# A change to a kernel

A Trainium2 kernel in Tile. Each change is traced through the code before it is run; then its result is given, and at the end why.

## The inputs

From the reference program:

~~~python
D_MODEL = 1024
BATCH = 1
SEQ = 2048
DEPTH = 1
CHUNK = 64
Q_BLOCK = 128
N_MIXERS = 2
EPS = 1e-6
NEG_INF = -1e30
N_MEM = 256
MEM_HEADS = 4
MEM_HEAD_DIM = 64
MEM_WIDTH = MEM_HEADS * MEM_HEAD_DIM
POOL_WINDOWS = (2, 4, 8, 16)
POOL_GROUPS = len(POOL_WINDOWS)
POOL_GROUP_DIM = 192
POOL_WIDTH = POOL_GROUPS * POOL_GROUP_DIM
MLA_HEADS = 6
QK_NOPE = 128
QK_ROPE = 64
V_HEAD = 128
Q_LORA = 384
KV_LORA = 256
MLA_WIDTH = MLA_HEADS * V_HEAD
ROPE_THETA = 10000.0
MIX_WIDTH = POOL_WIDTH + MEM_WIDTH
POOL_IN = POOL_WIDTH + MEM_WIDTH + MIX_WIDTH
MLA_IN = Q_LORA + KV_LORA + QK_ROPE + MEM_WIDTH + MIX_WIDTH
N_POOL_LAYERS = (DEPTH + N_MIXERS - 1) // N_MIXERS
N_MLA_LAYERS = DEPTH // N_MIXERS
kernel_name = "hybrid_pool_mla_memory_trunk"
_drawn_inputs = setup_inputs
def setup_inputs(seed: int = 0) -> dict:
    key = jax.random.key(seed)
    ks = jax.random.split(key, 20)
    f32 = jnp.float32
    def nrm(k, shape, fan_in):
        return jax.random.normal(k, shape, f32) * (fan_in ** -0.5)
    def gain(k, shape):
        return 1.0 + 0.02 * jax.random.normal(k, shape, f32)
    x = jax.random.normal(ks[0], (BATCH, SEQ, D_MODEL), f32)
    mem = jax.random.normal(ks[1], (BATCH, N_MEM, D_MODEL), f32)
    start = jax.random.randint(ks[2], (BATCH, 1), 0, 4096, dtype=jnp.int32)
    positions = (start + jnp.arange(SEQ, dtype=jnp.int32)[None, :]).astype(jnp.int32)
    return {
        "x": x,
        "mem": mem,
        "positions": positions,
        "norm_g": gain(ks[3], (DEPTH, D_MODEL)),
        "mem_norm_g": gain(ks[4], (D_MODEL,)),
        "w_mem_kv": nrm(ks[5], (DEPTH, D_MODEL, 2 * MEM_WIDTH), D_MODEL),
        "w_out": nrm(ks[6], (DEPTH, MIX_WIDTH, D_MODEL), MIX_WIDTH),
        "pool_w_in": nrm(ks[7], (N_POOL_LAYERS, D_MODEL, POOL_IN), D_MODEL),
        "pool_w_group": nrm(ks[8], (N_POOL_LAYERS, POOL_GROUPS, POOL_GROUP_DIM, POOL_GROUP_DIM), POOL_GROUP_DIM),
        "pool_scale": gain(ks[9], (N_POOL_LAYERS, POOL_WIDTH)),
        "mla_w_in": nrm(ks[10], (N_MLA_LAYERS, D_MODEL, MLA_IN), D_MODEL),
        "mla_q_norm_g": gain(ks[11], (N_MLA_LAYERS, Q_LORA)),
        "mla_w_uq": nrm(ks[12], (N_MLA_LAYERS, Q_LORA, MLA_HEADS * (QK_NOPE + QK_ROPE)), Q_LORA),
        "mla_kv_norm_g": gain(ks[13], (N_MLA_LAYERS, KV_LORA)),
        "mla_w_ukv": nrm(ks[14], (N_MLA_LAYERS, KV_LORA, MLA_HEADS * (QK_NOPE + V_HEAD)), KV_LORA),
        "final_norm_g": gain(ks[15], (D_MODEL,)),
    }
def setup_inputs(seed=0):
    import zlib
    import numpy as np
    out = dict(_drawn_inputs(seed))
    spreads = {}
    factors = {'norm_g': 5.063, 'mem_norm_g': 27.433, 'pool_scale': 21.235, 'final_norm_g': 8.17}
    for name, (base, spread) in spreads.items():
        noise = np.random.default_rng([zlib.crc32(name.encode()), seed]).standard_normal(out[name].shape)
        drawn = base * np.exp(spread * noise) if base else spread * noise
        out[name] = __import__('jax').numpy.asarray(drawn.astype(out[name].dtype))
    for name, factor in factors.items():
        out[name] = (out[name] * factor).astype(out[name].dtype)
    return out
~~~

## The kernel

This version passes the check below. Lines that stand in the diff are not repeated here, as marked.

~~~python
from contextlib import ExitStack
import concourse.bass as bass
import concourse.tile as tile
from concourse import mybir
from concourse.masks import make_identity
from concourse._compat import with_exitstack
F32 = mybir.dt.float32
F32R = mybir.dt.float32r
BF16 = mybir.dt.bfloat16
AF = mybir.ActivationFunctionType
ALU = mybir.AluOpType
AX = mybir.AxisListType
P = 128
D = 1024
S = 2048
KT = D // P
KH = KT // 2
BT = 512
NB = S // BT
QT = BT // P
NMEM = 256
GD = 192
NJ = 6
WINDOWS = (2, 4, 8, 16)
HALO = 16
EPS = 1e-6
N = HALO + BT
def _cast(nc, eng, hi, src):
    if eng == "pool":
        return nc.gpsimd.tensor_scalar(hi, src, 1.0, 1.0, ALU.mult, ALU.mult)
    if eng == "act":
        return nc.scalar.copy(hi, src)
    return nc.vector.tensor_copy(hi, src)
def _split(nc, hi, lo, src, hi_eng, lo_eng="dve"):
    _cast(nc, hi_eng, hi, src)
    e = nc.gpsimd if lo_eng == "pool" else nc.vector
    return e.tensor_tensor(out=lo, in0=src, in1=hi.bitcast(F32), op=ALU.subtract)
def _mm3(nc, ps, ahi, alo, bhi, blo, start, stop, **kw):
    nc.tensor.matmul(ps, lhsT=ahi, rhs=bhi, start=start, stop=False, **kw)
    nc.tensor.matmul(ps, lhsT=ahi, rhs=blo, start=False, stop=False, **kw)
    nc.tensor.matmul(ps, lhsT=alo, rhs=bhi, start=False, stop=stop, **kw)
@with_exitstack
def trunk(ctx, tc, x, xT, mem, memT, norm_g, mem_norm_g, w_mem, w_out, w_in, w_uT, w_g, p_scale, final_g,
          cinv, out):
    nc = tc.nc
    sp = nc.sync
    pool = lambda name, bufs, **kw: ctx.enter_context(tc.tile_pool(name=name, bufs=bufs, **kw))
    const = pool("const", 1)
    sl = pool("sl", 1)
    raw = pool("raw", 4)
    st = pool("st", 2)
    ch = pool("ch", 4)
    zw = pool("zw", 4)
    up = pool("up", 2)
    sgp = pool("sgp", 2)
    att = pool("att", 2)
    small = pool("small", 4)
    ps_mm = pool("ps_mm", 4, space=bass.MemoryType.PSUM)
    ps_s = pool("ps_s", 2, space=bass.MemoryType.PSUM)
    ps_t = pool("ps_t", 2, space=bass.MemoryType.PSUM)
    dram = pool("dram", 1, space=bass.MemoryType.DRAM)
    def raw_tile(shape=(P, D)):
        return raw.tile(list(shape), F32, name="raw")
    def slot(n, shape=(P, KH, BT), dt=F32R):
        return sl.tile(list(shape), dt, name=f"x{n}")
    def zz(shape, dt=F32):
        n = 1
        for v in shape[1:]:
            n *= v
        t = zw.tile([P, HALO + D], dt, name="zz")[:, :n]
        if len(shape) == 3:
            t = t.rearrange("p (a b) -> p a b", a=shape[1])
        return t
    def long_tiles():
        return [att.tile([P, D], F32, name=n, **({} if n == "mq" else {"bufs": 1})) for n in ("mq", "mq", "pth", "ptl")]
    def sub(eng, o, a, b):
        return eng.tensor_tensor(out=o, in0=a, in1=b, op=ALU.subtract)
    def add(eng, o, a, b):
        return eng.tensor_tensor(out=o, in0=a, in1=b, op=ALU.add)
    zeros = up.tile([P, BT], F32, name="u")
# ... lines 81 to 101 stand in the diff
            if i % 2 == 0:
                t = slot(slots[i // 2], (P, 2, D), F32)
            rows.append(t[:, i % 2, :])
            how(out=rows[i], in_=x[b * BT + i * P:b * BT + (i + 1) * P, :])
        return rows
    def load_columns(b, slots):
        halves = [slot(n, dt=F32) for n in slots]
        for kh in range(2):
            for k in range(0, KH, 2):
                load(out=halves[kh][:, k:k + 2, :], in_=xT[b, :, kh * KH + k:kh * KH + k + 2, :])
        return halves
    def load_tile(w, how=sp.dma_start):
# ... lines 114 to 123 stand in the diff
        how(out=r2, in_=w2)
        return r1, r2
    gx = const.tile([P, KT], F32, name="gx")
    nc.scalar.dma_start(out=gx, in_=norm_g)
    gm = const.tile([P, KT], F32, name="gm")
    nc.scalar.dma_start(out=gm, in_=mem_norm_g)
    psc = const.tile([P, NJ], F32, name="psc")
    nc.scalar.dma_start(out=psc, in_=p_scale.rearrange("(j p) -> p j", p=P))
    ident = const.tile([P, P], F32, name="ident")
    make_identity(nc, ident)
    half = const.tile([P, QT], F32, name="half")
    nc.vector.memset(half, -0.5)
    halo = const.tile([P, NJ, HALO], F32, name="halo")
    nc.vector.memset(halo, 0.0)
    ci = const.tile([P, NJ, HALO], F32, name="ci")
    def rstd_of(ssq, n):
        v = small.tile([P, QT], F32, name="var")
        nc.vector.tensor_scalar(v[:, :n], ssq, 1.0 / D, EPS, ALU.mult, ALU.add)
# ... lines 142 to 156 stand in the diff
    def squares(rows):
        ss = small.tile([P, QT], F32, name="ss")
        for t in range(QT):
# ... lines 160 to 185 stand in the diff
            sp.dma_start(out=rb[a], in_=rows[a].rearrange("t p -> (t p)").rearrange("(o f) -> o f", o=1)
                         .broadcast_to([P, BT]))
        r = []
        for kk in (k, k + KH):
            rt = raw_tile((P, 2, BT))
            sp.dma_start(out=rt, in_=xT[2 * s:2 * s + 2, :, kk, :].rearrange("b p t -> p b t"))
            for a in range(2):
                nc.vector.scalar_tensor_tensor(out=rt[:, a, :], in0=rt[:, a, :], scalar=gx[:, kk:kk + 1],
                                               in1=rb[a], op0=ALU.mult, op1=ALU.mult)
            r.append(rt)
        t = raw_tile((P, 2, BT))
        t4 = rb[0]
        b11, b12, b21, b22 = r[0][:, 0, :], r[0][:, 1, :], r[1][:, 0, :], r[1][:, 1, :]
        t1, t2 = t[:, 0, :], t[:, 1, :]
        combine(b11, b12, b21, b22, t1, t2, t4)
        forms = {1: b11, 2: b21, 3: b22, 4: t4, 5: t1, 6: t2, 7: b12}
        for p, v in forms.items():
            if p in X:
                _split(nc, X[p][0][:, k, :], X[p][1][:, k, :], v, "act")
            else:
                nc.gpsimd.dma_start(out=xs_d[k, :, AT[p], :], in_=v)
    def x_slots(ps):
        return {p: tuple(slot(n) for n in PLACE[p]) for p in ps}
    def x_later(p):
        X = x_slots((p,))[p]
        for k in range(0, KH, 2):
            rt = zz((P, 2, BT))
            sp.dma_start(out=rt, in_=xs_d[k:k + 2, :, AT[p], :].rearrange("k p t -> p k t"))
            for kk in range(2):
                _split(nc, X[0][:, k + kk, :], X[1][:, k + kk, :], rt[:, kk, :], "act")
# ... lines 216 to 222 stand in the diff
            r = slice(64 * l, 64 * l + 64)
# ... lines 224 to 260 stand in the diff
                k = 4 * c + kk
                g = gm[:, k:k + 1]
                nc.scalar.mul(mh[c][:, kk, :], mt[:, kk, :], g)
                nc.vector.scalar_tensor_tensor(out=ml[c][:, kk, :], in0=mt[:, kk, :], scalar=g,
# ... lines 265 to 274 stand in the diff
                xh, xl = mh[k // 4][:, k % 4, :], ml[k // 4][:, k % 4, :]
                for p in range(2):
                    w = slice(p * P, (p + 1) * P)
                    _mm3(nc, pk[p], hi[:, w], lo[:, w], xh, xl, k == 0, k == KT - 1)
                for t in range(2):
# ... lines 280 to 288 stand in the diff
            kf = att.tile([P, NMEM], F32, name="pr")
            nc.vector.tensor_tensor(out=kf, in0=pk[p], in1=rmb, op=ALU.mult)
# ... lines 291 to 298 stand in the diff
            src = vf.rearrange("p (a h d) -> p a h d", a=2, h=2)
            for h in range(2):
                hi, lo = slice(64 * h, 64 * h + 64), slice(64 - 64 * h, 128 - 64 * h)
                _split(nc, vhl[:, t, :, h, hi], vhl[:, t, :, h, lo], src[:, :, h, :], "act")
    def chunk(src, hi_eng, shape=(P, BT), lo_eng="dve"):
        hi = ch.tile(list(shape), F32R, name="wh")
        lo = ch.tile(list(shape), F32R, name="wl")
        _split(nc, hi, lo, src, hi_eng, lo_eng)
        return hi, lo
    br_d = [dram.tile([NJ, P, 2, BT], F32, name=f"br_d{s}") for s in range(2)]
    g_d = [dram.tile([8, P, 2, BT], F32, name=f"g_d{s}") for s in range(2)]
    o_d = [dram.tile([2, P, 2, BT], F32, name=f"o_d{s}") for s in range(2)]
    q_d = [dram.tile([2, 2, P, 2, BT], F32, name=f"q_d{s}") for s in range(2)]
    def group(X, pair, take, between):
        r1, r2 = pair
        a11, a12, a21, a22 = r1[:, :KH], r1[:, KH:], r2[:, :KH], r2[:, KH:]
        s1, s2 = (st.tile([P, KH, P], F32, name="s") for _ in range(2))
        g = nc.vector
        add(g, s1, a21, a22)
        sub(g, s2, s1, a11)
        sub(g, a21, a11, a21)
        forms = {1: a11, 2: a12, 3: a12, 4: a22, 5: s1, 6: s2, 7: a21}
        bank = {}
        def product(p, onto=None):
            hi, lo = chunk(forms[p], "act", (P, KH, P))
            ps = bank[p] = bank[onto] if onto else ps_mm.tile([P, BT], F32, name="mm")
            for k in range(KH):
                _mm3(nc, ps, hi[:, k, :], lo[:, k, :], X[p][0][:, k, :], X[p][1][:, k, :], k == 0 and not onto,
                     k == KH - 1, skip_group_check=onto is not None)
            between()
            return ps
        p1 = product(1)
        u2 = up.tile([P, BT], F32, name="u")
# ... lines 332 to 374 stand in the diff
        return take
    def take_pool(s, j0):
        zs = {}
        left = {}
        def windows(j, z):
            g0, g1 = (P * j) // GD, (P * j + 64) // GD
            nc.gpsimd.tensor_copy(z[:, :HALO], halo[:, j, :])
            if s == 0:
                nc.gpsimd.tensor_copy(halo[:, j, :], z[:, D:])
            gates = []
            for a in range(2):
                gates.append(sgp.tile([P, BT], F32, name="sg"))
                sp.dma_start(out=gates[a], in_=g_d[s][j, :, a, :])
            prev, off, sums = z, 0, {}
            for g in range(g1 + 1):
                step = 1 << g
                cur = zz((P, HALO + D))
                rows = slice(0, P) if g <= g0 else slice(64, P)
                o = off + step
                for c0, c1 in ((o, N), (N, HALO + D)):
                    nc.gpsimd.tensor_tensor(out=cur[rows, c0:c1], in0=prev[rows, c0:c1],
                                            in1=prev[rows, c0 - step:c1 - step], op=ALU.add)
                prev, off = cur, o
                sums[g] = cur
            yt = sums[g1][:, HALO:]
            for g, rr in ([(g0, slice(0, P))] if g0 == g1 else [(g0, slice(0, 64)), (g1, slice(64, P))]):
                if s == 0:
                    e = small.tile([P, HALO], F32, name="edge")
                    nc.vector.tensor_tensor(out=e[rr], in0=sums[g][rr, HALO:2 * HALO], in1=ci[rr, j, :], op=ALU.mult)
                nc.vector.scalar_tensor_tensor(out=yt[rr], in0=sums[g][rr, HALO:], scalar=1.0 / WINDOWS[g],
                                               in1=z[rr, HALO:], op0=ALU.mult, op1=ALU.subtract)
                if s == 0:
                    nc.vector.tensor_tensor(out=yt[rr, :HALO], in0=e[rr], in1=z[rr, HALO:2 * HALO], op=ALU.subtract)
            for a in range(2):
                v = yt[:, a * BT:(a + 1) * BT]
# ... lines 410 to 416 stand in the diff
            v = zs[i][:, HALO + a * BT:HALO + (a + 1) * BT]
# ... lines 418 to 424 stand in the diff
        return take
    class Attention:
        def __init__(self, s):
            self.s = s
            self.probs, self.pts, self.mq = {}, {}, {}
            self.n = 0
        def where(self, i):
            ap, t = divmod(i, QT)
            return ap // 2, ap % 2, t
        def scores(self, i):
            a, p, t = self.where(i)
            if t == 0:
                mq = self.mq[a, p] = att.tile([P, 2, BT], F32R, name="mq")
                for h in range(2):
                    r, o = slice(64 * h, 64 * h + 64), slice(64 - 64 * h, 128 - 64 * h)
                    sp.dma_start(out=mq[r, h, :].bitcast(F32), in_=q_d[self.s][p, 0, r, a, :])
                    sp.dma_start(out=mq[o, h, :].bitcast(F32), in_=q_d[self.s][p, 1, r, a, :])
            mq = self.mq[a, p]
            ps = ps_s.tile([P, 2, NMEM], F32, name="sc")
            for h in range(2):
                c = slice(t * P, (t + 1) * P)
                nc.tensor.matmul(ps[:, h, :], lhsT=mq[:, h, c], rhs=khi[:, p, h, :], start=True, stop=False)
                nc.tensor.matmul(ps[:, h, :], lhsT=mq[:, h, c], rhs=klo[:, p, h, :], start=False, stop=True)
            nm = small.tile([P, 2], F32, name="nm")
            nc.vector.tensor_reduce(out=nm, in_=ps, axis=AX.X, op=ALU.max, negate=True)
            pr = att.tile([P, 2, NMEM], F32, name="pr")
            su = small.tile([P, 2], F32, name="su")
            for h in range(2):
                nc.scalar.activation(out=pr[:, h, :], in_=ps[:, h, :], func=AF.Exp, bias=nm[:, h:h + 1],
                                     accum_out=su[:, h:h + 1])
            rc = small.tile([P, 2], F32, name="rc")
            nc.vector.reciprocal(rc, su)
            for h in range(2):
                nc.scalar.mul(pr[:, h, :], pr[:, h, :], rc[:, h:h + 1])
            self.probs[i] = pr
        def transposes(self, i):
            u, v = divmod(i, 2)
            if v == 0:
                self.pts[u] = tuple(att.tile([P, 4, NMEM], F32R, name=n, bufs=1) for n in ("pth", "ptl"))
            pr = self.probs.pop(i)
            ps = ps_t.tile([P, 4, P], F32, name="pt")
            for h in range(2):
                for kt in range(2):
                    nc.tensor.transpose(ps[:, 2 * h + kt, :], pr[:, h, kt * P:(kt + 1) * P], ident)
            c = slice(v * P, (v + 1) * P)
            _split(nc, self.pts[u][0][:, :, c], self.pts[u][1][:, :, c], ps, "act")
        def mix(self, u):
            a, p, t = self.where(2 * u)
            th, tl = self.pts.pop(u)
            ps = ps_s.tile([P, 2, NMEM], F32, name="sc")
            for h in range(2):
                for kt in range(2):
                    n = 2 * h + kt
                    for part in (th, tl):
                        nc.tensor.matmul(ps[:, h, :], lhsT=vhl[:, kt, p, h, :], rhs=part[:, n, :],
                                         start=kt == 0 and part is th, stop=kt == 1 and part is tl)
            pm = att.tile([P, NMEM], F32, name="pr")
            for h in range(2):
                r, o = slice(64 * h, 64 * h + 64), slice(64 - 64 * h, 128 - 64 * h)
                nc.scalar.copy(pm[r], ps[o, h, :])
                nc.vector.tensor_tensor(out=pm[r], in0=ps[r, h, :], in1=pm[r], op=ALU.add)
            sp.dma_start(out=o_d[self.s][p, :, a, t * P:t * P + NMEM], in_=pm)
        def step(self):
            n = self.n
            self.n += 1
            if n < 16:
                self.scores(n)
            if 1 <= n < 17:
                self.transposes(n - 1)
            if n >= 2 and n % 2 == 0 and n < 18:
                self.mix((n - 2) // 2)
    halves = [slice(0, BT), slice(BT, D)]
    def branch(s, e, bh, bl, tile):
        rt = tile()
        if e < NJ:
            sp.dma_start(out=rt, in_=br_d[s][e])
        else:
            sp.dma_start(out=rt, in_=o_d[s][e - NJ])
            sg = tile()
            sp.dma_start(out=sg, in_=g_d[s][e])
            for a in range(2):
                nc.vector.tensor_tensor(out=rt[:, a, :], in0=rt[:, a, :], in1=sg[:, a, :], op=ALU.mult)
        for a in range(2):
            _split(nc, bh[a, e // KH][:, e % KH, :], bl[a, e // KH][:, e % KH, :], rt[:, a, :], "act")
    def sum_sq(src, acc):
        junk = sgp.tile([P, BT], F32, name="sg")[:, :src.shape[-1]]
        nc.scalar.activation(out=junk, in_=src, func=AF.Square, accum_out=acc)
    def project_out(s, bh, bl, orders, between):
        end = s == 1
        gf = []
        for c in halves:
            gf.append(up.tile([P, BT], F32, name="u"))
            sp.dma_start(out=gf[-1], in_=final_g[c].rearrange("(o d) -> o d", o=1).broadcast_to([P, BT]))
        r0 = 2 * s * BT
        NT = 2 * QT
        hs = []
        def load_rows():
            hs.extend(long_tiles() + [zz((P, D)) for _ in range(4)])
            for t in range(NT):
                sp.dma_start(out=hs[t], in_=x[r0 + t * P:r0 + (t + 1) * P, :])
        sso = small.tile([P, 3, NT], F32, name="sso", bufs=2)
        def finish(t):
            ro = small.tile([P, 1], F32, name="rstdo")
            nc.gpsimd.tensor_tensor(out=ro, in0=sso[:, 1, t:t + 1], in1=half[:, :1], op=ALU.pow)
            for c in halves if end else [slice(0, D)]:
                h = hs[t][:, c]
                if not end:
                    for n, g in zip(halves, gf):
                        nc.vector.scalar_tensor_tensor(out=h[:, n], in0=h[:, n], scalar=ro, in1=g, op0=ALU.mult,
                                                       op1=ALU.mult)
                elif c.start:
                    nc.vector.tensor_scalar_mul(h, h, ro)
                elif t < NT - 1:
                    nc.gpsimd.tensor_scalar(h, h, ro, 1.0, ALU.mult, ALU.mult)
                else:
                    nc.scalar.mul(h, h, ro)
                store = sp if end else nc.scalar
                store.dma_start(out=out[r0 + t * P:r0 + (t + 1) * P, c], in_=h)
        for dh in range(2):
            cols = halves[dh]
            pss = [[pl.tile([P, BT], F32, name=n)] for pl, n in [(ps_mm, "mm")] * 4 + [(ps_s, "sc")] * 2 + [(ps_t, "pt")] * 2]
            for ic, c in enumerate(orders[dh]):
                wr = raw_tile((P, 2, BT))
                sp.dma_start(out=wr, in_=w_out[c, dh])
                ws = [chunk(wr[:, kk, :], "act") for kk in range(2)]
                if dh == 0 and ic == 2:
                    load_rows()
                between(dh, ic)
                rounds = [[(kk, t)] for kk in range(2) for t in range(NT)]
                if ic == 3:
                    rounds = [[(kk, t) for kk in range(2)] for t in range(NT)]
                for todo in rounds:
                    for kk, t in todo:
                        e = 2 * c + kk
                        tk = slice(t % QT * P, (t % QT + 1) * P)
                        ah, al = bh[t // QT, e // KH], bl[t // QT, e // KH]
                        _mm3(nc, pss[t][0], ah[:, e % KH, tk], al[:, e % KH, tk], ws[kk][0], ws[kk][1],
                             ic == 0 and kk == 0, ic == 3 and kk == 1)
            for t in range(NT):
                h = hs[t][:, cols]
                added = nc.vector.tensor_tensor(out=h, in0=pss[t][0], in1=h, op=ALU.add)
                acc, var = sso[:, 2, t:t + 1], sso[:, dh, t:t + 1]
                sum_sq(h, acc)
                nc.vector.tensor_scalar(var, acc, 1.0 / D, sso[:, 0, t:t + 1] if dh else EPS, ALU.mult, ALU.add)
                if end:
                    with tc.issue_after(added.ins):
                        (nc.vector if dh else nc.gpsimd).tensor_tensor(out=h, in0=h, in1=gf[dh], op=ALU.mult)
                if dh and t:
# ... lines 573 to 582 stand in the diff
            self.when = {int(start + every * i) for i in range(18)}
        def __call__(self):
            self.n += 1
            if self.n in self.when:
                self.at.step()
            for f in self.hooks.get(self.n, ()):
# ... lines 589 to 617 stand in the diff
        tile_of(0, kind, j, {a: xs[a] for a in blocks}, steps)
    for p in (5, 7, 3, 4):
        X1[p] = x_later(p)
    PAIRS = [("q", 0), ("g", 4), ("z", 4), ("g", 2), ("g", 0), ("z", 2), ("z", 0), ("g", 6)]
    NP = 7 * len(PAIRS)
    def project_in(s, X, between):
        for kind, j in PAIRS:
            pair = (w_in[0], w_in[1]) if kind == "q" else (w_in[2 + j], w_in[3 + j]) if kind == "g" else (w_z[j], w_z[j + 1])
            take = take_query(s, 0) if kind == "q" else take_gate(s, j) if kind == "g" else take_pool(s, j)
            group(X, load_pair(*pair), take, between)
    HALF = ((0, 0), (1, 0), (0, 1), (1, 1))
    places = [[PLACE[p] for p in ps] for ps in ((1, 6, 2, 5), (7, 3, 4, 1))]
    bhl = [({}, {}), ({}, {})]
    def open_half(s, hf):
        for i, (a, h) in enumerate(HALF):
            if h == hf:
                for m in range(2):
                    bhl[s][m][a, h] = slot(places[s][i][m])
    def bring(s, hf, es, by):
        if (0, hf) not in bhl[s][0]:
            open_half(s, hf)
        for e in es:
            branch(s, e, *bhl[s], lambda: (zz if by == "zz" else raw_tile)((P, 2, BT)))
    project_in(1, X1, Steps(1, 10, 2, {NP - 4: [lambda: bring(0, 0, (0, 1, 2, 3), "zz")],
                                       NP - 2: [lambda: bring(0, 1, (4, 5, 6, 7), "zz")]}))
    def some(dh, ic):
        if dh == 0 and ic > 1:
            bring(1, 0, (2 * ic - 4, 2 * ic - 3), "raw")
        elif dh and ic > 1:
            bring(1, 1, (2 * ic, 2 * ic + 1), "raw")
    for s in range(2):
        project_out(s, *bhl[s], ((0, 1, 2, 3), (0, 1, 2, 3)), some if s == 0 else lambda dh, ic: None)
def kernel(**inputs):
    import numpy as np
    import concourse.bacc as bacc
    from concourse.bass_utils import run_bass_kernel_spmd as run
    a = {k: np.asarray(v) for k, v in inputs.items()}
    c = np.ascontiguousarray
    x = c(a["x"][0])
    w_in = a["pool_w_in"][0]
    pw = NJ * P
    def tiles(w):
        return w.reshape(KT, P, -1, P).transpose(2, 1, 0, 3)
    ut = w_in[:, :pw].T.reshape(4, GD, KT, P)
    ua = ut[:, :P].transpose(2, 1, 0, 3)
    ub = ut[:, P:].reshape(2, 2 * 64, KT, P).transpose(2, 1, 0, 3)
    rows = np.arange(P)[:, None] + P * np.arange(NJ)[None, :]
    win = np.asarray(WINDOWS, np.float32)[rows // GD]
    cnt = np.minimum(np.arange(1, HALO + 1, dtype=np.float32)[None, None, :], win[:, :, None])
    args = {
        "x": x,
        "xT": c(x.reshape(NB, BT, KT, P).transpose(0, 3, 2, 1)),
        "mem": c(a["mem"][0]),
        "memT": c(a["mem"][0].reshape(NMEM, 2, 4, P).transpose(1, 3, 2, 0)),
        "norm_g": c(a["norm_g"][0].reshape(KT, P).T),
        "mem_norm_g": c(a["mem_norm_g"].reshape(KT, P).T),
        "w_mem": c(a["w_mem_kv"][0].reshape(4, 2, P, 2 * NMEM).transpose(0, 2, 1, 3)),
        "w_out": c(a["w_out"][0].reshape(4, 2, P, 2, BT).transpose(0, 3, 2, 1, 4)),
        "w_in": c(tiles(w_in[:, pw:])),
        "w_uT": c(np.concatenate([ua, ub], axis=2)),
        "w_g": c(a["pool_w_group"][0]),
        "p_scale": c(a["pool_scale"][0]),
        "final_g": c(a["final_norm_g"]),
        "cinv": (1.0 / cnt).astype(np.float32),
    }
    nc = bacc.Bacc("TRN2", target_bir_lowering=False, num_devices=1)
    aps = {k: nc.dram_tensor(f"in_{k}", v.shape, mybir.dt.from_np(v.dtype), kind="ExternalInput").ap()
           for k, v in args.items()}
    aps["out"] = nc.dram_tensor("out_y", (S, D), F32, kind="ExternalOutput").ap()
    with tile.TileContext(nc, schedule_with_timeline_sim=True) as tc:
        trunk(tc, **aps)
    r = run(nc, [{f"in_{k}": v for k, v in args.items()}], core_ids=[0])
    return r.results[0]["out_y"].reshape(1, S, D)
~~~

## The check

Each version is built for the chip and then run in the instruction-level simulator with its race detector on. The run must end, and the outputs must be finite and agree with the reference within bounds. A version can fail by a data race, a semaphore race, a deadlock, NaN or inf, wrong values, a read of memory that it has not written, or a refusal by the build. The simulator fills memory that was never written with NaN and refuses most reads of bytes that still belong to an earlier tile. Tile gives a tile its slot at its first write; tiles of one tag take their slots in the order in which the code first writes them, while other ready work may be reordered; a deadlock over slots is found when the kernel is built.

## Change 1, to the kernel above

~~~diff
--- before.py
+++ after.py
@@ -81,21 +81,11 @@
     nc.gpsimd.memset(zeros, 0.0)
     zeros = zeros.bitcast(BF16)[:, :BT]
     idle = ps_t.tile([P, BT], F32, name="pt")
-    for _ in range(7):
+    for _ in range(10):
         nc.tensor.matmul(idle, lhsT=zeros[:, :P], rhs=zeros, start=True, stop=True)
     def load(**kw):
         return tc.keep_in_program_order(sp.dma_start(**kw))
     PLACE = {1: (8, 9), 6: (10, 11), 2: (12, 13), 5: (0, 1), 7: (2, 3), 3: (4, 5), 4: (6, 7)}
-    wga = raw_tile((P, 4, GD))
-    wgb = st.tile([P, 2, GD], F32, name="s")
-    wus = [t[:, :6 * P].rearrange("p (g d) -> p g d", g=6) for t in long_tiles() + [zz((P, D)) for _ in range(4)]]
-    for g in range(0, 4, 2):
-        load(out=wga[:, g:g + 2], in_=w_g[g:g + 2, 0:128, :].rearrange("g c e -> c g e"))
-        load(out=wus[0][:, g:2 + 2 * g], in_=w_uT[0, :, g:2 + 2 * g])
-    for l in range(2):
-        load(out=wgb[64 * l:64 * l + 64], in_=w_g[l::2, 128:192, :].rearrange("g c e -> c g e"))
-    for k in range(1, KT):
-        load(out=wus[k], in_=w_uT[k])
     def load_rows_of(b, slots, how):
         rows = []
         for i in range(QT):
@@ -114,10 +104,26 @@
         wr = raw_tile((P, KT, P))
         how(out=wr, in_=w)
         return wr
-    xrow = [load_rows_of(0, (8, 9), load)]
-    xcol = [load_columns(0, (12, 13))]
-    ahead = [load_tile(w_in[j], load) for j in range(2)]
-    xrow.append(load_rows_of(1, (10, 11), load))
+    def load_q(j):
+        wr = raw_tile((P, KT, P))
+        return wr, [lambda h=h: load(out=wr[:, h * KH:(h + 1) * KH], in_=w_in[j, :, h * KH:(h + 1) * KH]) for h in range(2)]
+    wq0, first = load_q(0)
+    xcol = [[slot(n, dt=F32) for n in (8, 9)]]
+    for kh in range(2):
+        first[kh]()
+        for k in range(0, KH, 2):
+            load(out=xcol[0][kh][:, k:k + 2, :], in_=xT[0, :, kh * KH + k:kh * KH + k + 2, :])
+    ahead = [wq0, load_tile(w_in[1], load)]
+    xcol.append(load_columns(1, (10, 11)))
+    xrow = [load_rows_of(0, (12, 13), load)]
+    ahead.append(load_tile(w_in[7], load))
+    xrow.append(load_rows_of(1, (8, 9), load))
+    wga = att.tile([P, D], F32, name="pth", bufs=1)[:, :4 * GD].rearrange("p (g e) -> p g e", g=4)
+    wgb = st.tile([P, 2, GD], F32, name="s")
+    load(out=wga, in_=w_g[:, 0:128, :].rearrange("g c e -> c g e"))
+    for l in range(2):
+        load(out=wgb[64 * l:64 * l + 64], in_=w_g[l::2, 128:192, :].rearrange("g c e -> c g e"))
+    mts = [att.tile([P, 4, NMEM], F32, name="mq") for _ in range(2)]
     def load_pair(w1, w2, how=sp.dma_start):
         r1, r2 = raw_tile((P, KT, P)), raw_tile((P, KT, P))
         how(out=r1, in_=w1)
@@ -142,15 +148,12 @@
         r = small.tile([P, QT], F32, name="rstd")
         nc.gpsimd.tensor_tensor(out=r[:, :n], in0=v[:, :n], in1=half[:, :n], op=ALU.pow)
         return r
-    def rows_sq(src, t, acc):
-        sp.dma_start(out=t, in_=src)
-        nc.scalar.activation(out=t, in_=t, func=AF.Square, accum_out=acc)
     def bcast_cols(r, n, dst):
-        ps = ps_mm.tile([P, BT], F32, name="mm")
+        ps = ps_t.tile([P, BT], F32, name="pt")
+        rb = sgp.tile([P, BT], F32, name="sg")[:, :n * P].rearrange("p (t f) -> p t f", t=n)
+        nc.vector.tensor_copy(rb, r[:, :n].unsqueeze(2).broadcast_to([P, n, P]))
         for t in range(n):
-            rb = small.tile([P, P], F32, name="rb", bufs=1)
-            nc.vector.tensor_copy(rb, r[:, t:t + 1].broadcast_to([P, P]))
-            nc.tensor.matmul(ps[:, t * P:(t + 1) * P], lhsT=rb, rhs=ident, start=True, stop=True)
+            nc.tensor.matmul(ps[:, t * P:(t + 1) * P], lhsT=rb[:, t, :], rhs=ident, start=True, stop=True)
         nc.vector.tensor_copy(dst, ps[:, :n * P])
     xs_d = dram.tile([KH, P, 7, BT], F32, name="xs_d")
     AT = {1: 0, 7: 1, 2: 2, 3: 3, 5: 4, 6: 5, 4: 6}
@@ -160,26 +163,26 @@
             nc.scalar.activation(out=rows[t], in_=rows[t], func=AF.Square, accum_out=ss[:, t:t + 1])
         return rstd_of(ss, QT)
     def first_block(a):
-        rb = sgp.tile([P, BT], F32, name="sg")
-        bcast_cols(squares(xrow[a]), QT, rb)
         hl = [(slot(2 * a + 4 * kh), slot(2 * a + 4 * kh + 1)) for kh in range(2)]
         for k in range(KT):
-            v = xcol[a][k // KH][:, k % KH, :]
-            nc.vector.scalar_tensor_tensor(out=v, in0=v, scalar=gx[:, k:k + 1], in1=rb, op0=ALU.mult, op1=ALU.mult)
-            _split(nc, hl[k // KH][0][:, k % KH, :], hl[k // KH][1][:, k % KH, :], v, "act")
+            v, (hi, lo) = xcol[a][k // KH][:, k % KH, :], (h[:, k % KH, :] for h in hl[k // KH])
+            nc.scalar.mul(hi, v, gx[:, k:k + 1])
+            nc.vector.scalar_tensor_tensor(out=lo, in0=v, scalar=gx[:, k:k + 1], in1=hi.bitcast(F32), op0=ALU.mult,
+                                           op1=ALU.subtract)
         return hl
+    norms = {}
+    def first_norm(a):
+        norms[a] = up.tile([P, BT], F32, name="u")
+        bcast_cols(squares(xrow[a]), QT, norms[a])
     def combine(b11, b12, b21, b22, t1, t2, t4):
         g = nc.vector
         sub(g, t1, b12, b11)
         sub(g, t2, b22, t1)
         sub(g, b12, b22, b12)
         sub(g, t4, b21, t2)
-    def row_stats(s):
-        rows = dram.tile([2, QT, P], F32, name="rows")
-        for a in range(2):
-            r = load_rows_of(2 * s + a, (10 + 2 * a, 11 + 2 * a), sp.dma_start)
-            sp.dma_start(out=rows[a].rearrange("t p -> p t"), in_=squares(r))
-        return rows
+    def row_stats(s, a, rows):
+        r = load_rows_of(2 * s + a, (10 + 2 * a, 11 + 2 * a), sp.dma_start)
+        sp.dma_start(out=rows[a].rearrange("t p -> p t"), in_=squares(r))
     def stage_forms(s, k, rows, X):
         rb = [st.tile([P, BT], F32, name="s") for _ in range(2)]
         for a in range(2):
@@ -216,7 +219,8 @@
         return X
     w_z = dram.tile([NJ, P, KT, P], F32, name="w_z")
     def fold():
-        tails = [[pl.tile([P, 2, GD], F32R, name=n) for _ in range(2)] for pl, n in ((att, "pr"), (up, "u"))]
+        low = att.tile([P, D], F32R, name="ptl", bufs=1)[:, :4 * GD].rearrange("p (a l e) -> p a l e", a=2, l=2)
+        tails = [[att.tile([P, 2, GD], F32R, name="pr") for _ in range(2)], [low[:, a] for a in range(2)]]
         for t in tails[0] + tails[1]:
             nc.vector.memset(t.bitcast(F32), 0.0)
         for l in range(2):
@@ -224,37 +228,44 @@
             for a in range(2):
                 _split(nc, tails[0][a][r, l, :], tails[1][a][r, l, :], wgb[r, a, :], "dve")
         for k in range(KT):
-            zs = wus[k].rearrange("p g d -> p (g d)")
+            wu = raw_tile((P, 6, P))
+            sp.dma_start(out=wu, in_=w_uT[k])
+            zs = wu.rearrange("p g d -> p (g d)")
             ut = ch.tile([P, 2, 2, P], F32R, name=("wh", "wl")[k % 2])
-            nc.scalar.copy(ut[:, 0], wus[k][:, 4:6, :])
-            nc.gpsimd.tensor_tensor(out=ut[:, 1], in0=wus[k][:, 4:6, :], in1=ut[:, 0].bitcast(F32), op=ALU.subtract)
+            nc.scalar.copy(ut[:, 0], wu[:, 4:6, :])
+            nc.gpsimd.tensor_tensor(out=ut[:, 1], in0=wu[:, 4:6, :], in1=ut[:, 0].bitcast(F32), op=ALU.subtract)
             pss = [ps_mm.tile([P, 2, GD], F32, name="mm") for _ in range(2)]
             for a, ps in enumerate(pss):
                 for l in range(2):
-                    nc.tensor.matmul(ps[:, l, :], lhsT=wus[k][:, 2 * a + l, :], rhs=wga[:, 2 * a + l, :], start=l == 0,
+                    nc.tensor.matmul(ps[:, l, :], lhsT=wu[:, 2 * a + l, :], rhs=wga[:, 2 * a + l, :], start=l == 0,
                                      stop=False)
                 _mm3(nc, ps, ut[:, 0, a, :], ut[:, 1, a, :], tails[0][a], tails[1][a], False, True)
             for a, ps in enumerate(pss):
                 c = slice(2 * a * GD, 2 * (a + 1) * GD)
                 nc.scalar.copy(zs[:, c], ps.rearrange("p l e -> p (l e)"))
-            nc.scalar.dma_start(out=w_z[:, :, k, :].rearrange("j p f -> p j f"), in_=wus[k])
+            sp.dma_start(out=w_z[:, :, k, :].rearrange("j p f -> p j f"), in_=wu)
     khi = const.tile([P, 2, 2, NMEM], F32R, name="khi")
     klo = const.tile([P, 2, 2, NMEM], F32R, name="klo")
     vhl = const.tile([P, 2, 2, 2, P], F32R, name="vhl")
     def long(name):
         return att.tile([P, D], F32, name=name, **({} if name == "mq" else {"bufs": 1}))
     def load_memory():
-        mts = [long("mq").rearrange("p (k n) -> p k n", k=4) for _ in range(2)]
-        wrs = [long(n) for n in ("pth", "ptl")]
         for c in range(2):
-            load(out=mts[c], in_=memT[c])
-        for c in range(2):
-            load(out=wrs[c].rearrange("p (k n) -> p k n", k=2), in_=w_mem[c])
-        return mts, wrs
+            sp.dma_start(out=mts[c], in_=memT[c])
+        wrs = []
+        for n in (8, 9):
+            t = slot(n, (P, 2, 2, 2 * NMEM), F32)
+            for i in range(2):
+                sp.dma_start(out=t[:, i], in_=w_mem[len(wrs)])
+                wrs.append(t[:, i])
+        rows = [long(n) for n in ("pth", "ptl")]
+        for t in range(2):
+            sp.dma_start(out=rows[t], in_=mem[t * P:(t + 1) * P, :])
+        return wrs, rows
     def memory(loaded):
         mh, ml = ([zz((P, 4, NMEM), F32R) for _ in range(2)] for _ in range(2))
         ssm = small.tile([P, 2], F32, name="ssm", bufs=1)
-        mts, wrs = loaded
+        wrs, rows = loaded
         for c in range(2):
             mt = mts[c]
             for kk in range(4):
@@ -265,10 +276,7 @@
                                                in1=mh[c][:, kk, :].bitcast(F32), op0=ALU.mult, op1=ALU.subtract)
         pk = [pl.tile([P, NMEM], F32, name=n) for pl, n in ((ps_s, "sc"), (ps_t, "pt")) for _ in range(2)]
         for c in range(4):
-            if c > 1:
-                wrs.append(long("mq"))
-                sp.dma_start(out=wrs[c].rearrange("p (k n) -> p k n", k=2), in_=w_mem[c])
-            wr = wrs[c].rearrange("p (k n) -> p k n", k=2)
+            wr = wrs[c]
             for kk in range(2):
                 k = 2 * c + kk
                 hi, lo = chunk(wr[:, kk, :], "pool")
@@ -280,9 +288,9 @@
                     w = slice(t * P, (t + 1) * P)
                     _mm3(nc, pk[2 + t], xh[:, w], xl[:, w], hi[:, NMEM:], lo[:, NMEM:], k == 0, k == KT - 1)
         for t in range(2):
-            rows_sq(mem[t * P:(t + 1) * P, :], long(("pth", "ptl")[t]), ssm[:, t:t + 1])
+            nc.scalar.activation(out=rows[t], in_=rows[t], func=AF.Square, accum_out=ssm[:, t:t + 1])
         rm = rstd_of(ssm, 2)
-        rmb = up.tile([P, NMEM], F32, name="u")
+        rmb = sgp.tile([P, BT], F32, name="sg")[:, :NMEM]
         bcast_cols(rm, 2, rmb)
         nc.vector.tensor_scalar_mul(rmb, rmb, 0.125)
         for p in range(2):
@@ -291,8 +299,8 @@
             for h in range(2):
                 r, o = slice(64 * h, 64 * h + 64), slice(64 - 64 * h, 128 - 64 * h)
                 _split(nc, khi[r, p, h, :], klo[r, p, h, :], kf[r], "act")
-                nc.scalar.dma_start(out=khi[o, p, h, :].bitcast(F32), in_=khi[r, p, h, :].bitcast(F32))
-                nc.scalar.dma_start(out=klo[o, p, h, :].bitcast(F32), in_=klo[r, p, h, :].bitcast(F32))
+                nc.gpsimd.dma_start(out=khi[o, p, h, :].bitcast(F32), in_=khi[r, p, h, :].bitcast(F32))
+                nc.gpsimd.dma_start(out=klo[o, p, h, :].bitcast(F32), in_=klo[r, p, h, :].bitcast(F32))
         for t in range(2):
             vf = att.tile([P, NMEM], F32, name="pr")
             nc.vector.tensor_scalar_mul(vf, pk[2 + t], rm[:, t:t + 1])
@@ -332,43 +340,51 @@
         nc.scalar.copy(u2, p1)
         p6 = product(6)
         add(nc.vector, u2, p6, u2)
-        take(0, 0, product(2, 1), None)
+        take(0, 0, product(2, 1), None, None)
         sub(g, a12, a12, s2)
         p5 = product(5)
         u4 = up.tile([P, BT], F32, name="u")
         add(nc.vector, u4, p5, u2)
         p7 = product(7)
-        take(1, 1, p7, u4)
-        take(0, 1, product(3, 5), u2)
-        take(1, 0, product(4, 7), u2)
-    def tile_in(xs, wr, take, between):
+        take(1, 1, p7, ALU.add, u4)
+        take(0, 1, product(3, 5), ALU.add, u2)
+        take(1, 0, product(4, 7), ALU.add, u2)
+    unscaled = {0: [], 1: []}
+    def tile_in(xs, wr, ws, take, between):
         ps = {a: ps_mm.tile([P, BT], F32, name="mm") for a in xs}
         for kh in range(2):
-            hi, lo = chunk(wr[:, kh * KH:(kh + 1) * KH], "act", (P, KH, P))
+            if len(ws) <= kh:
+                ws.append(chunk(wr[:, kh * KH:(kh + 1) * KH], "act", (P, KH, P)))
+            hi, lo = ws[kh]
             for a, hl in xs.items():
                 for k in range(KH):
                     _mm3(nc, ps[a], hi[:, k, :], lo[:, k, :], hl[kh][0][:, k, :], hl[kh][1][:, k, :], k + kh == 0,
                          kh == 1 and k == KH - 1)
                 between()
         for a in xs:
-            take(0, a, ps[a], None)
+            def scaled(a=a):
+                take(0, a, ps[a], ALU.mult, norms[a])
+            if a in norms:
+                scaled()
+            else:
+                unscaled[a].append(scaled)
     def take_query(s, p0):
-        def take(i, a, ps, rest):
+        def take(i, a, ps, op, rest):
             p = p0 + i
             src = ps
             if rest is not None:
                 src = sgp.tile([P, BT], F32, name="sg")
-                add(nc.vector, src, ps, rest)
+                nc.vector.tensor_tensor(out=src, in0=ps, in1=rest, op=op)
             q = zz((P, 2, BT), F32R)
             _split(nc, q[:, 0, :], q[:, 1, :], src, "act")
             for i in range(2):
                 sp.dma_start(out=q_d[s][p, i, :, a, :], in_=q[:, i, :].bitcast(F32))
         return take
     def take_gate(s, j):
-        def take(i, a, ps, rest):
+        def take(i, a, ps, op, rest):
             sg = sgp.tile([P, BT], F32, name="sg")
             if rest is not None:
-                add(nc.vector, sg, ps, rest)
+                nc.vector.tensor_tensor(out=sg, in0=ps, in1=rest, op=op)
                 ps = sg
             nc.scalar.activation(out=sg, in_=ps, func=AF.Silu)
             nc.scalar.dma_start(out=g_d[s][j + i, :, a, :], in_=sg)
@@ -410,7 +426,7 @@
                 nc.vector.scalar_tensor_tensor(out=v, in0=v, scalar=psc[:, j:j + 1], in1=gates[a], op0=ALU.mult,
                                                op1=ALU.mult)
             sp.dma_start(out=br_d[s][j], in_=yt.rearrange("p (a t) -> p a t", a=2))
-        def take(i, a, ps, rest):
+        def take(i, a, ps, op, rest):
             if i not in zs:
                 zs[i] = zz((P, HALO + D))
                 left[i] = 2
@@ -418,7 +434,7 @@
             if rest is None:
                 nc.scalar.copy(v, ps)
             else:
-                add(nc.vector, v, ps, rest)
+                nc.vector.tensor_tensor(out=v, in0=ps, in1=rest, op=op)
             left[i] -= 1
             if not left[i]:
                 windows(j0 + i, zs[i])
@@ -573,10 +589,7 @@
                     with tc.issue_after(added.ins):
                         finish(t - 1)
         finish(NT - 1)
-    fold()
-    xa = first_block(0)
-    xcol.append(load_columns(1, (8, 9)))
-    loaded = load_memory()
+    loaded = []
     class Steps:
         def __init__(self, s, start, every, hooks):
             self.at, self.hooks, self.n = Attention(s), hooks, 0
@@ -589,29 +602,36 @@
                 f()
     def tile_of(s, kind, j, xs, between):
         if kind == "q":
-            wr = ahead.pop(0) if ahead else load_tile(w_in[j])
-            tile_in(xs, wr, take_query(s, j), between)
+            tile_in(xs, ahead[j], qws[j], take_query(s, j), between)
         elif kind == "g":
-            tile_in(xs, load_tile(w_in[2 + j]), take_gate(s, j), between)
+            tile_in(xs, ahead[2] if j == 5 else load_tile(w_in[2 + j]), [], take_gate(s, j), between)
         else:
-            tile_in(xs, load_tile(w_z[j]), take_pool(s, j), between)
+            tile_in(xs, load_tile(w_z[j]), [], take_pool(s, j), between)
+    qws = [[], []]
     state = {}
     X1 = {}
-    def stats():
-        sp.dma_start(out=ci, in_=cinv)
-        state["rows"] = row_stats(1)
+    def stats(a):
+        if not a:
+            sp.dma_start(out=ci, in_=cinv)
+            state["rows"] = dram.tile([2, QT, P], F32, name="rows")
+        row_stats(1, a, state["rows"])
     def stage(k):
         if not X1:
             X1.update(x_slots((1, 6, 2)))
         stage_forms(1, k, state["rows"], X1)
-    TILES = [("q", 0, (0,)), ("q", 1, (0,)), ("g", 5, (0, 1)), ("q", 0, (1,)), ("q", 1, (1,))]
-    TILES += [(kind, j, (0, 1)) for kind, j in (("g", 4), ("z", 5), ("g", 3), ("z", 4), ("g", 2), ("z", 3), ("g", 1), ("z", 2),
-                                                ("g", 0), ("z", 1), ("z", 0), ("g", 6), ("g", 7))]
-    hooks = {8: [lambda: memory(loaded)], 16: [stats]}
+    TILES = [("q", 0, (0,)), ("q", 1, (0,)), ("q", 0, (1,)), ("q", 1, (1,))]
+    TILES += [(kind, j, (0, 1)) for kind, j in (("g", 5), ("g", 4), ("z", 5), ("g", 3), ("z", 4), ("g", 2), ("z", 3), ("g", 1),
+                                                ("z", 2), ("g", 0), ("z", 1), ("z", 0), ("g", 6), ("g", 7))]
+    def norm(a):
+        first_norm(a)
+        for f in unscaled[a]:
+            f()
+    hooks = {7: [lambda: norm(0)], 10: [lambda: norm(1)], 12: [fold, lambda: loaded.extend(load_memory())],
+             17: [lambda: memory(loaded)], 18: [lambda: stats(0)], 21: [lambda: stats(1)]}
     for k in range(KH):
-        hooks[24 + 7 * k] = [lambda k=k: stage(k)]
-    steps = Steps(0, 18, 2.5, hooks)
-    xs = {0: xa}
+        hooks[25 + 7 * k] = [lambda k=k: stage(k)]
+    steps = Steps(0, 20, 2.5, hooks)
+    xs = {0: first_block(0)}
     for kind, j, blocks in TILES:
         if 1 in blocks and 1 not in xs:
             xs[1] = first_block(1)
~~~

### Trace

1. Hunks in order.
 - Top: 10 warm-up matmuls instead of 7; early loads of `wga`, `wgb` and `wus` removed.
 - Loads: `load_q` added; `xcol[0]` on x8/x9, `xcol[1]` on x10/x11, `xrow[0]` on x12/x13, `xrow[1]` on x8/x9; three `raw` tiles ahead; `wga` in tag `pth`; `mts` in `mq`.
 - `bcast_cols`: PSUM tile moves from `ps_mm`/"mm" to `ps_t`/"pt"; `rb` moves to `sg`.
 - `first_block`: no rstd; `first_norm` puts rstd in a `u` tile. `row_stats` takes one `a`.
 - `fold`: low tails in `ptl`; `wu` in `raw`, loaded per k; stores on SP.
 - `load_memory`: `mts`, `wrs` in x8/x9, `rows` in `pth`/`ptl`. `memory`: `rmb` in `sg`; khi/klo DMAs on gpsimd.
 - `group`, the takes and `tile_in`: an `op` argument, delayed scaling, kept chunks.
 - End: tile order, hooks 7, 10, 12, 17, 18, 21 and 25+7k, steps from 20.

2. Does delayed scaling keep the values? `hi` is x·g rounded, `lo` is x·g − hi. The projection is linear, and rstd depends only on the token, which is the free axis of `ps[a]`; `norms[a]` is [P, BT] with the same tokens along its columns. `tensor_tensor(out=..., in0=ps, in1=rest, op=op)` has one PSUM and one SBUF input, which the Trainium skill allows on VectorE. `take(1, 1, p7, ALU.add, u4)` and its companions keep the additions of `group`. The values are unchanged apart from rounding.

3. Do the "mm" banks suffice? Each tile calls `between()` twice: q0(0) n=1,2; q1(0) n=3,4; q0(1) n=5,6; q1(1) n=7,8; g5 n=9,10; g4 n=11,12. By q1(1), four banks hold unscaled results. Hook 7 runs `norm(0)`, whose closures read the q0 and q1 banks of block 0, so two banks come free for g5. Hook 10 frees the other two for g4. `fold` at n=12 rotates through the two g5 banks, since g5's `scaled()` ran after n=10. At n=7 the closures already stand in `unscaled[0]`, and q1(1) appends to `unscaled[1]` at its end, before n=10. No closure is lost.

4. Chunks: `qws[0]` and `qws[1]` hold 4 `wh` and 4 `wl`, exactly the 4 slots of `ch`. g5's first chunk takes the slot of q0's, last read by q0(1), which is earlier code. That closes.

5. x8/x9: `xrow[1]` waits for `xcol[0]`, whose readers in `first_block(0)` need `gx` (loaded on the scalar queue) and the earlier SP loads only. `wga` and `wgb` stand behind it on SP, and `first_block(0)` needs neither. Then `wrs` waits for `squares(xrow[1])` at hook 10; X1's form 1 comes at hook 25, after `memory` at 17. Shape (P, 2, 2, 512) is 2048 elements, as is (P, KH, BT). x10 to x13 follow likewise: xcol[1] and xrow[0], then the row statistics at 18 and 21, then forms 6 and 2.

6. `u` has 2 slots: `zeros`, then `norms[0]`, then `norms[1]` in the slot that `zeros` leaves after the warm-up. `tails` and `rmb` have left the tag, and the next `u` tiles are in `group`, after the last `scaled()`. No conflict here.

7. `pth`/`ptl`: `wga` and `low` are last read in `fold`; `rows` is loaded after it. `raw`: wq0, w_in[1], w_in[7] and g4's tile make four; `wu` for k=0 takes the slot of wq0, long since chunked. `mts` is first written at n=12 and read at 17, before attention's `mq` from 20.

8. "pt" in `memory`: `ps_t = pool("ps_t", 2, ...)`. The line `pk = [pl.tile([P, NMEM], F32, name=n) for pl, n in ((ps_s, "sc"), (ps_t, "pt")) for _ in range(2)]` gives pk[2] and pk[3] both "pt" slots once the `_mm3` calls write them. Their only printed readers are `nc.vector.tensor_scalar_mul(vf, pk[2 + t], rm[:, t:t + 1])`, near the end. Between them stands `bcast_cols(rm, 2, rmb)`, which now writes `ps = ps_t.tile([P, BT], F32, name="pt")`, a third tile of the tag. Before the change this was an "mm" tile.

9. Can the scheduler run the `vf` reads first, since they need only pk and `rm`? `vf = att.tile([P, NMEM], F32, name="pr")` has the same tag as `kf = att.tile([P, NMEM], F32, name="pr")`, and tiles of one tag are first written in code order: kf(0), kf(1), vf(0), vf(1). Each kf is `tensor_tensor(out=kf, in0=pk[p], in1=rmb, ...)` and needs `rmb`. `rmb` is the copy out of the third "pt" tile. So that tile waits for pk[2] or pk[3], which waits for vf(0), which waits for kf(0), which waits for `rmb`, which waits for that tile. The cycle is closed.

10. Could another "pt" slot be free? The pool has two; `idle` and the tiles of `norm(0)` and `norm(1)` are already gone, and the pk pair fills both. pk[2] and pk[3] are both written at k=0 of the accumulation and must last until `vf`. They precede the third tile in code order, so it cannot go first; it also needs `rm`, which does not depend on pk. Nothing breaks the cycle.

11. Remaining places: at hooks 7 and 10 `bcast_cols` uses "pt" with no other live holder. `rmb` and `rb` fill the two `sg` slots, `rb` written first and freed by its matmuls. The gpsimd DMAs of khi/klo are plain copies, legal on that queue.

12. Weighing: scaling, slots and shapes elsewhere hold. The cycle over "pt" and "pr" in `memory` does not depend on the schedule, and would be met while the kernel is built, before anything runs. The forecast is a deadlock.

Verdict before the run: it deadlocks (chance of passing: 6 in 100).

### Result

The version deadlocked.

~~~text
DeadlockException: Deadlock detected!
Tile mq_1730 (needed by I-1731, InstDMACopy from kernel.py::456) is waiting for a slot of tag 'mq' (without tag= or offset=, a tile's tag is its name) of pool 'att' (bufs=2); all of that tag's slots are held by mq_1368, mq_994.
Tile pt_897 (needed by I-900, InstMatmult from kernel.py::156) is waiting for a slot of tag 'pt' (without tag= or offset=, a tile's tag is its name) of pool 'ps_t' (bufs=2); all of that tag's slots are held by pt_760, pt_761.
Tile mm_1499 (needed by I-1505, InstMatmult from kernel.py::39) is waiting for a slot of tag 'mm' (without tag= or offset=, a tile's tag is its name) of pool 'ps_mm' (bufs=4); all of that tag's slots are held by mm_1044, mm_1045, mm_1338, mm_1339.
Tile wh_1784 (needed by I-1786, InstTensorCopy from kernel.py::32) is waiting for a slot of tag 'wh' (without tag= or offset=, a tile's tag is its name) of pool 'ch' (bufs=4); all of that tag's slots are held by wh_1501, wh_1529, wh_1623, wh_1675.
Tile raw_1967 (needed by I-1968, InstTensorTensor from kernel.py::77) is waiting for a slot of tag 'raw' (without tag= or offset=, a tile's tag is its name) of pool 'raw' (bufs=4); all of that tag's slots are held by raw_1780, raw_1886, raw_1959, raw_1963.
If the tiles on a line above must be live at the same time, raise bufs= for their tag or give some of them another tag.
  line 707, in kernel: with tile.TileContext(nc, schedule_with_timeline_sim=True) as tc:
~~~

## Trying a fix

Steps 8 to 10 found it: pt_760 and pt_761 are pk[2] and pk[3], and pt_897 is the tile of `bcast_cols(rm, 2, rmb)`. Only this call needs an "mm" bank; at hooks 7 and 10 all four hold unscaled products, so those calls keep "pt".

~~~diff
--- before.py
+++ after.py
@@ -149,6 +149,6 @@
         nc.gpsimd.tensor_tensor(out=r[:, :n], in0=v[:, :n], in1=half[:, :n], op=ALU.pow)
         return r
-    def bcast_cols(r, n, dst):
-        ps = ps_t.tile([P, BT], F32, name="pt")
+    def bcast_cols(r, n, dst, banks=ps_t, tag="pt"):
+        ps = banks.tile([P, BT], F32, name=tag)
         rb = sgp.tile([P, BT], F32, name="sg")[:, :n * P].rearrange("p (t f) -> p t f", t=n)
         nc.vector.tensor_copy(rb, r[:, :n].unsqueeze(2).broadcast_to([P, n, P]))
@@ -292,5 +292,5 @@
         rm = rstd_of(ssm, 2)
         rmb = sgp.tile([P, BT], F32, name="sg")[:, :NMEM]
-        bcast_cols(rm, 2, rmb)
+        bcast_cols(rm, 2, rmb, ps_mm, "mm")
         nc.vector.tensor_scalar_mul(rmb, rmb, 0.125)
         for p in range(2):
~~~

`between()` stands in the loop over blocks, so g5 covers n=9 to 12, g4 13 to 16, z5 17 to 20. At hook 17 z5 holds two "mm" banks and g4's takes have released the other two, so the broadcast finds one; `rmb`, kf, vf and both pk banks then drain. The mq, wh and raw waits look like followers. No space is added. A hidden race or later slot fault remains possible. Chance of passing: 86 in 100.

The patched version passed the check.

The pass confirms that the "pt" cycle is gone and that no second fault shows; the patched version was not run on a chip. It cures the fault, giving up "pt" for this call only. Untested alternative: the `vf` loop before this broadcast.

Two claims are false. "all four hold unscaled products": at hook 7 q1(1) is unfinished; at hook 10 two banks are g5's. "z5 holds two": only block 0's is written.

## Why change 1 failed

A tile gets its slot at its first write, and tiles of one tag are first written in code order. That rule comes from the check as stated; the cycle through `rmb`, "pr" and "pt" comes from the code. Before the change the broadcast in `memory` wrote a tile of tag "mm", which it shares with the projections but not with `pk`, so it never waited for a slot of `pk[2]` or `pk[3]`.

On a chip. The build stops while the instructions are being ordered, so no program exists and nothing reaches a chip.

The trace in hindsight. The verdict before the run was right, and steps 8 to 10 decided it.

Step 3 is false: "Each tile calls `between()` twice". The call stands inside `for a, hl in xs.items()`, so a two-block tile calls it four times: g5 has 9 to 12 and g4 has 13 to 16. Its "`fold` at n=12 rotates through the two g5 banks" rests on a false reason too: in code order g5's `scaled()` comes after n=12, and `fold` can start in the two that `norm(1)` freed.

Step 7 is false: "g4's tile make four". g4 is loaded after `fold`, so `wu` for k=0 is the fourth raw tile and k=1 takes the slot of `wq0`. Neither error touches the cycle. The pass of the patched version settles, for this check, the doubts of steps 2 to 7.

To carry over. When a helper's PSUM tile moves to another tag, list at each call which tiles of that tag are still unread, and check whether their readers wait, through data or through first-write order of their own output tag, for the helper's result. The build deadlocks when tiles whose readers wait in this way hold every slot of the tag.
